# A change to a kernel

A Trainium2 kernel in Tile. Each change is traced through the code before it is run; then its result is given, and at the end why.

## The inputs

From the reference program:

~~~python
D_MODEL = 1024
BATCH = 1
SEQ = 256
DEPTH = 2
PLE_DIM = 256
D_FF = 2816
NORM_EPS = 1e-6
NEG_INF = -1e30
NUM_BUCKETS = 32
MAX_DISTANCE = 128
A_HEADS = 4
A_HEAD_DIM = 64
A_QBLOCK = 128
B_HEADS = 8
B_GROUPS = 2
B_REP = B_HEADS // B_GROUPS
B_HEAD_DIM = 64
B_CMP_LEN = 32
B_CMP_STRIDE = 16
B_CMP_HIDDEN = 256
B_SEL_BLOCK = 64
B_SEL_TOPK = 16
B_WINDOW = 512
B_QBLOCK = 64
B_SEL_FORCE = 1e6
C_HEADS = 8
C_GROUPS = 2
C_REP = C_HEADS // C_GROUPS
C_HEAD_DIM = 64
C_WINDOW = 128
C_QBLOCK = 128
A_WIDTH = A_HEADS * 2 * A_HEAD_DIM
B_WIDTH = B_HEADS * B_HEAD_DIM
B_KV = B_GROUPS * B_HEAD_DIM
C_WIDTH = C_HEADS * C_HEAD_DIM
C_KV = C_GROUPS * C_HEAD_DIM
N_BIAS_HEADS = A_HEADS + B_HEADS + C_HEADS
IN_SPLITS = (A_WIDTH, A_WIDTH, A_WIDTH,
             B_WIDTH, B_KV, B_KV, B_KV, B_KV, B_KV, B_KV, 3 * B_HEADS,
             C_WIDTH, C_KV, C_KV,
             D_MODEL, D_MODEL, D_MODEL)
kernel_name = "hybrid_diff_nsa_swa_macaron_trunk"
def setup_inputs(seed: int = 0) -> dict:
    key = jax.random.key(seed)
    ks = jax.random.split(key, 20)
    def nrm(k, shape, scale):
        return jax.random.normal(k, shape, jnp.float32) * scale
    return {
        'x': nrm(ks[0], (BATCH, SEQ, D_MODEL), 1.0),
        'p': nrm(ks[1], (DEPTH, BATCH, SEQ, PLE_DIM), 1.0),
        'norm_g': 1.0 + nrm(ks[2], (DEPTH, 4, D_MODEL), 0.05),
        'ffn1_wi': nrm(ks[3], (DEPTH, D_MODEL, 2 * D_FF), D_MODEL ** -0.5),
        'ffn1_wo': nrm(ks[4], (DEPTH, D_FF, D_MODEL), D_FF ** -0.5),
        'w_in': nrm(ks[5], (DEPTH, D_MODEL, D_IN), D_MODEL ** -0.5),
        'diff_lambda': nrm(ks[6], (DEPTH, 4, A_HEAD_DIM), 0.1),
        'diff_subln': 1.0 + nrm(ks[7], (DEPTH, 2 * A_HEAD_DIM), 0.05),
        'nsa_cmp_pos': nrm(ks[8], (DEPTH, 2, B_CMP_LEN, B_HEAD_DIM), 0.1),
        'nsa_cmp_w1': nrm(ks[9], (DEPTH, 2, B_CMP_LEN * B_HEAD_DIM, B_CMP_HIDDEN), (B_CMP_LEN * B_HEAD_DIM) ** -0.5),
        'nsa_cmp_w2': nrm(ks[10], (DEPTH, 2, B_CMP_HIDDEN, B_HEAD_DIM), B_CMP_HIDDEN ** -0.5),
        'swa_sinks': nrm(ks[11], (DEPTH, C_HEADS), 0.5),
        'w_branch': nrm(ks[12], (DEPTH, 3, A_WIDTH, D_MODEL), A_WIDTH ** -0.5),
        'w_out': nrm(ks[13], (DEPTH, D_MODEL, D_MODEL), D_MODEL ** -0.5),
        'ffn2_wi': nrm(ks[14], (DEPTH, D_MODEL, 2 * D_FF), D_MODEL ** -0.5),
        'ffn2_wo': nrm(ks[15], (DEPTH, D_FF, D_MODEL), D_FF ** -0.5),
        'w_ple': nrm(ks[16], (DEPTH, PLE_DIM, D_MODEL), PLE_DIM ** -0.5),
        'w_ple_gate': nrm(ks[17], (DEPTH, D_MODEL, D_MODEL), D_MODEL ** -0.5),
        'rel_bias': nrm(ks[18], (NUM_BUCKETS, N_BIAS_HEADS), 0.5),
        'final_norm': 1.0 + nrm(ks[19], (D_MODEL,), 0.05),
    }
def setup_inputs(seed=0):
    import zlib
    import numpy as np
    out = dict(_drawn_inputs(seed))
    spreads = {}
    factors = {'nsa_cmp_pos': 3.125, 'swa_sinks': 6.608}
    for name, (base, spread) in spreads.items():
        noise = np.random.default_rng([zlib.crc32(name.encode()), seed]).standard_normal(out[name].shape)
        drawn = base * np.exp(spread * noise) if base else spread * noise
        out[name] = jnp.asarray(drawn.astype(out[name].dtype))
    for name, factor in factors.items():
        out[name] = (out[name] * factor).astype(out[name].dtype)
    return out
~~~

## The kernel

This version passes the check below. Parts that the changes do not touch are left out, as marked.

~~~python
import math
from contextlib import ExitStack
import numpy as np
import concourse.bass as bass
import concourse.tile as tile
from concourse import mybir
from concourse._compat import with_exitstack
F32 = mybir.dt.float32
F32R = mybir.dt.float32r
U16 = mybir.dt.uint16
AF = mybir.ActivationFunctionType
ALU = mybir.AluOpType
AX = mybir.AxisListType
D, SEQ, DEPTH = 1024, 256, 2
# ... lines 15 to 17 left out
NT = SEQ // 128
NK = D // 128
NF = DFF // 128
FG = DFF // 256
BUCKETS, MAXDIST = 32, 128
NB = 20
REV = 384
SUB = 1024
SKEW = 8
AHEAD = 2
RAWS = 4
WBUFS = 6
FIRST, LAST = 7, 3
SPLIT = 16
# ... lines 32 to 48 left out
def _in_columns():
    sizes = [512, 512, 512, 512, 128, 128, 128, 128, 128, 128, 24, 512, 128, 128, 1024, 1024, 1024]
    names = "aq ak av bq bkc bvc bks bvs bkw bvw bg cq ck cv ga gb gc".split()
    at, pos = {}, 0
    for n, s in zip(names, sizes):
        at[n] = np.arange(pos, pos + s)
        pos += s
    gates = at["bg"].reshape(2, 2, 2, 3).transpose(3, 0, 2, 1).reshape(-1)
    cols = {
        "A0": np.concatenate([at["aq"][:256], at["ak"][:256]]),
        "A1": np.concatenate([at["aq"][256:], at["ak"][256:]]),
        "A2": at["av"],
        "Bk": np.concatenate([at["bkc"], at["bvc"], at["bks"], at["bkw"]]),
        "Bv": np.concatenate([at["bvs"], at["bvw"], gates]),
        "Bq": at["bq"],
        "Ck": np.concatenate([at["ck"], at["cv"]]),
        "Cq": at["cq"],
    }
    for b in "abc":
        for c in range(2):
            cols[f"g{b}{c}"] = at["g" + b][512 * c:512 * c + 512]
    return cols
def _subs(w, per):
    k, n = w.shape
    return w.reshape(k // (128 * per), per, 128, n).transpose(0, 2, 1, 3).reshape(-1, 128, per * n)
def _stream(i, x):
    cols = _in_columns()
    win = x["w_in"][i]
    def ffn(n, wi, wo):
        for f in range(FG):
            if f == FG - 1:
                w = np.concatenate([wi[:, 256 * f:256 * f + 256], wi[:, DFF + 256 * f:DFF + 256 * f + 256]], 1)
            else:
                o = DFF * (f % 2) + 256 * (f - f % 2)
                w = wi[:, o:o + 512]
            yield f"{n}{f}", _subs(w, 2)
        for c in range(2):
            yield f"{n}o{c}", _subs(wo[:, 512 * c:512 * c + 512], 2)
    def branch(b):
        for c in range(2):
            n = f"g{'abc'[b]}{c}"
            yield n, _subs(win[:, cols[n]], 2)
            yield f"br{b}{c}", _subs(x["w_branch"][i, b][:, 512 * c:512 * c + 512], 2)
# ... lines 92 to 98 stand in the diff
    for c in range(2):
        yield f"wo{c}", _subs(x["w_out"][i][:, 512 * c:512 * c + 512], 2)
    yield from ffn("F", x["ffn2_wi"][i], x["ffn2_wo"][i])
    for c in range(2):
        yield f"pp{c}", _subs(x["w_ple"][i][:, 512 * c:512 * c + 512], 2)
    for c in range(2):
        yield f"pg{c}", _subs(x["w_ple_gate"][i][:, 512 * c:512 * c + 512], 2)
def _layout(x):
    cols = _in_columns()
    xt = x["x"].reshape(NT, 128, NK, 128).transpose(0, 3, 2, 1).reshape(NT, 128, D)
    g = np.concatenate([x["norm_g"].reshape(DEPTH * 4, D), x["final_norm"].reshape(1, D)], 0)
    w2 = x["nsa_cmp_w2"].reshape(DEPTH, 2, 2, 128, 64).transpose(0, 3, 1, 2, 4)
    w2 = np.concatenate([w2[:, :, 0, :, None].repeat(2, 3).reshape(DEPTH, 128, 256),
                         w2[:, :, 1].reshape(DEPTH, 128, 128)], 2)
    pos = x["nsa_cmp_pos"].reshape(DEPTH, 2, 2, 8, 128).transpose(0, 4, 1, 2, 3).reshape(DEPTH, 128, 32)
    sinks = x["swa_sinks"].reshape(DEPTH, 2, 2, 2).transpose(0, 1, 3, 2).reshape(DEPTH, 8)
    return {
        "x": x["x"].reshape(SEQ, D),
        "xt": xt,
        "wbv": np.stack([x["w_in"][i][:, cols["Bv"]].reshape(NK, 128, 280).transpose(1, 0, 2).reshape(128, -1)
                         for i in range(DEPTH)]),
        "w2": w2,
        "pos": pos,
        "pT": x["p"].reshape(DEPTH, SEQ, 2, 128).transpose(0, 3, 2, 1).reshape(DEPTH, 128, 2 * SEQ),
        "ngt": g.reshape(-1, NK, 128).transpose(2, 0, 1).reshape(128, -1),
        "gfin": x["final_norm"].reshape(1, D),
        "lamp": x["diff_lambda"].reshape(DEPTH, 256),
        "subln": x["diff_subln"].T,
        "sinks": sinks,
        "relb": x["rel_bias"][:, _head_order()],
    }
def _constants():
    u = np.arange(REV)
    dist = u - 127
    n = np.maximum(dist, 0)
    nf = np.maximum(n, 1).astype(np.float32)
    big = 16 + (np.log(nf / np.float32(16)) / np.float32(math.log(MAXDIST / 16)) * np.float32(16)).astype(np.int32)
    bucket = np.where(n < 16, n, np.minimum(big, BUCKETS - 1))
    onehot = (bucket[None, :] == np.arange(BUCKETS)[:, None]).astype(np.float32)
    dead = np.zeros((NB, REV), np.float32)
    dead[:, dist < 0] = NEG
    dead[12:, dist >= 128] = NEG
    ql, t, m = np.arange(128)[:, None, None], np.arange(2)[None, :, None], np.arange(16)[None, None, :]
# ... lines 142 to 151 stand in the diff
    for name, parts in (("late", LATE), ("kept", KEPT)):
        rows = [host.pop(n) for n, _ in parts]
        host[name] = np.concatenate([np.concatenate([r, np.zeros((128 - len(r), r.shape[1]), np.float32)], 0) for r in rows], 1)
    return host
class Flow:
    def __init__(self):
        self.lanes = {}
    def start(self, side, pace, lane=0):
        self.lanes.setdefault(lane, [[], 0.0])[0].append((side, pace))
        return side
    def step(self, lane):
        if next(lane[0][0][0], self) is self:
            lane[0].pop(0)
    def tick(self):
        for lane in self.lanes.values():
            if lane[0]:
                lane[1] += lane[0][0][1]
                while lane[1] >= 1.0 and lane[0]:
                    lane[1] -= 1.0
                    self.step(lane)
    def join(self, side, ready=lambda: False):
        while not ready() and any(s is side for lane in self.lanes.values() for s, _ in lane[0]):
# ... lines 174 to 177 left out
def trunk(ctx: ExitStack, tc: tile.TileContext, a: dict, out: bass.AP, index: list):
    nc = tc.nc
    PS = bass.MemoryType.PSUM
    flow = Flow()
    base = ctx.enter_context(tc.tile_pool(name="base", bufs=1))
    psum = ctx.enter_context(tc.tile_pool(name="psum", bufs=1, space=PS))
    dram = ctx.enter_context(tc.tile_pool(name="dram", bufs=1, space=bass.MemoryType.DRAM))
    def bank(tag, bufs, name):
        return psum.tile([128, 512], F32, tag=tag, bufs=bufs, name=name)
    def mm_bank(name):
        return bank("mm", 2, name)
    wide = [True, 0]
    def product_bank(name):
        wide[1] += 1
        return bank("s" if wide[0] and wide[1] % 4 >= 2 else "mm", 2, name)
    def tp_bank(name):
        return bank("tp", 3, name)
    def y_bank(name):
        return bank("y", 1, name)
    def blk(name):
        return base.tile([128, 2, NK, 128], F32R, tag="blk", bufs=6, name=name)
    def stage(name="stage"):
        return base.tile([128, 512], F32, tag="stage", bufs=4, name=name)
    def sub(o, x, y):
        nc.vector.tensor_tensor(o, x, y, op=ALU.subtract)
    def split(hi, lo, src, scale=None):
        if scale is None:
            nc.scalar.activation(hi, src, AF.Copy)
            sub(lo, src, hi.bitcast(F32))
        else:
            nc.scalar.activation(hi, src, AF.Copy, scale=scale)
            nc.vector.scalar_tensor_tensor(lo, src, scale, hi.bitcast(F32), op0=ALU.mult, op1=ALU.subtract)
    def mul3(ps, xh, xl, wh, wl, start, stop, **kw):
        nc.tensor.matmul(ps, xh, wh, start=start, stop=False, **kw)
        nc.tensor.matmul(ps, xh, wl, start=False, stop=False, **kw)
        nc.tensor.matmul(ps, xl, wh, start=False, stop=stop, **kw)
    def transposes(ps, srcs):
        w = srcs[0].shape[-1]
# ... lines 216 to 222 stand in the diff
            self.tiles, self.at = [None] * len(pieces), [None] * len(pieces)
            if push:
                for j in range(len(pieces)):
                    self.push(j)
# ... lines 227 to 232 stand in the diff
            hi, lo = self.tiles[j]
            s = slice((k % self.per) * self.width, (k % self.per + 1) * self.width)
            return hi[:, s], lo[:, s]
    fetched, between = [0], []
    def fetch(n):
        while fetched[0] < min(n, len(queue)):
            queue[fetched[0]]()
            fetched[0] += 1
    class Seven:
        def __init__(self, i, src, count, then, x, y, held):
            self.i, self.src, self.count, self.then = i, src, count, then
            self.x, self.y, self.held = x, y, held
            self.raw, self.tiles, self.at = {}, {}, {}
            self.following = None
        def parts(self, area):
            return [area[:, SUB * j:SUB * j + SUB] for j in range(self.count)]
        def begin(self):
            f, first = self.src["12"]
            p, y = where[self.i, f][0] + first, self.y()
            self.held.dma_start(y.rearrange("p (j n) -> p j n", j=self.count),
                                a["wst"][p:p + self.count].rearrange("j p n -> p j n"))
            self.raw["12"] = self.parts(y)
        def push(self, n):
            self.at[n] = len(queue)
            queue.append(lambda: self.make(n))
        def fill(self, n):
            f, first = self.src[n]
            self.raw[n] = []
            for j in range(self.count):
                raw = base.tile([128, SUB], F32, tag="raw", bufs=RAWS, name="raw")
                nc.sync.dma_start(raw, a["wst"][where[self.i, f][0] + first + j])
                self.raw[n].append(raw)
# ... lines 265 to 269 left out
        def make(self, n):
# ... lines 271 to 275 left out
            self.tiles[n] = []
            for raw in self.raw[n]:
                hi = base.tile([128, SUB], F32R, tag="wh", bufs=WBUFS, name="wh")
                lo = base.tile([128, SUB], F32R, tag="wl", bufs=WBUFS, name="wl")
                split(hi, lo, raw)
                self.tiles[n].append((hi, lo))
            if n in self.then:
                self.minus(*self.then[n])
            if n == "t3" and self.following:
                self.following.begin()
        def __call__(self, n):
            fetch(self.at[n] + AHEAD + 1)
            return [(hi[:, o:o + 512], lo[:, o:o + 512]) for hi, lo in self.tiles[n] for o in (0, 512)]
    def load(src, n, parts=1, apart=False):
        raw = base.tile([128, SUB], F32, tag="raw", bufs=RAWS, name="raw")
        if apart:
            both = base.tile([128, 2, SUB], F32R, tag="blk", bufs=6, name="wb")
            hi, lo = both[:, 0], both[:, 1]
        else:
            hi = base.tile([128, SUB], F32R, tag="wh", bufs=WBUFS, name="wh")
            lo = base.tile([128, SUB], F32R, tag="wl", bufs=WBUFS, name="wl")
        for p in range(parts):
            s = slice(p * n // parts, (p + 1) * n // parts)
            nc.sync.dma_start(raw[:, s], src[:, s])
            split(hi[:, s], lo[:, s], raw[:, s])
# ... lines 301 to 306 stand in the diff
        pos += c
    def streamed(i, name, width, push=True, apart=()):
        p, c = where[i, name]
        return Weights(width, [(a["wst"][p + j], SUB) for j in range(c)], SUB // width, push, apart)
    def last_product(lhs, nk, done, name, w):
        def run():
            for t, s in ((0, slice(0, 512)), (1, slice(0, 256)), (1, slice(256, 512))):
                ps = mm_bank(f"{name}{t}")[:, s]
                for k in range(nk):
                    wh, wl = w(k)
                    xh, xl = lhs(t, k)
                    mul3(ps, xh, xl, wh[:, s], wl[:, s], k == 0, k == nk - 1)
                done(t, ps, s)
        return run
    def product(lhs, nk, done, name, w, skew=SKEW):
        def run():
            ps = [None] * NT
            for step in range(nk + skew):
                for t, k in ((0, step), (1, step - skew)):
                    if 0 <= k < nk:
                        wh, wl = w(k)
# ... lines 328 to 330 left out
                        mul3(ps[t][:, :w.width], xh, xl, wh, wl, k == 0, k == nk - 1)
# ... lines 332 to 334 left out
                        flow.tick()
        return run
    class Norm:
        def __init__(self, row):
            self.row = row
            self.stat = [stats[:, row, t, :] for t in range(NT)]
            self.T = [None] * NT
            self.kept = None
        def keep(self):
            self.kept = base.tile([128, NT, NK, 128], F32, tag="blk", bufs=6, name="xg")
        def turned(self, t, k, src, pin=False):
            if self.T[t] is None:
                self.T[t] = blk("nT")
            T, n = self.T[t], src.shape[-1] // 128
            g = ngt[:, self.row, k:k + n]
            if self.row % 2 == 0 and self.row < 4 * DEPTH:
                if self.kept is None:
                    self.keep()
                scaled = self.kept[:, t, k:k + n, :]
            else:
                scaled = stage("scaled")[:, :128 * n].rearrange("p (m q) -> p m q", q=128)
            ins = [nc.vector.tensor_tensor(scaled, src.rearrange("p (m q) -> p m q", q=128), g[:, :, None].to_broadcast([128, n, 128]), op=ALU.mult),
# ... lines 357 to 361 left out
        def turn_late(self, t):
# ... lines 363 to 369 left out
            flow.start(side(), 1.0, ("nt", t))
# ... lines 371 to 392 left out
    def residual(norm, c, scale, final=False):
        s = slice(512 * c, 512 * c + 512)
# ... lines 395 to 406 left out
    def residual_last(norm, scale):
        def done(t, x, s):
            o = slice(512 + s.start, 512 + s.stop)
            st = norm.stat[t]
            add = nc.vector.scalar_tensor_tensor(h[:, t, o], x, scale(t), h[:, t, o], op0=ALU.mult, op1=ALU.add)
            if put_off:
                tc.keep_in_program_order(add)
                put_off.pop()()
# ... lines 415 to 418 left out
            if s.stop < 512:
# ... lines 420 to 424 left out
                put_off.append(rest)
# ... lines 426 to 435 left out
    def finish(t, start, stop):
        if not last:
            last.append(base.tile([128, SUB], F32, tag="raw", bufs=RAWS, name="gfin"))
            nc.sync.dma_start(last[0], rows(a["gfin"], [[1, D]]))
            last.append(base.tile([128, NT, D], F32, tag="blk", bufs=6, name="hg"))
# ... lines 441 to 444 left out
    def finished(t, extra, r):
# ... lines 446 to 448 left out
        o = slice(512 + extra, 1024)
        nc.vector.scalar_tensor_tensor(y[1][:, extra:], h[:, t, o], r, gfin[:, o], op0=ALU.mult, op1=ALU.mult)
        if extra:
            nc.vector.tensor_scalar(y[1][:, :extra], hg[:, t, 512:512 + extra], r, None, op0=ALU.mult)
        for k, queue in enumerate((nc.scalar, nc.sync)):
            queue.dma_start(out[t * 128:(t + 1) * 128, 512 * k:512 * k + 512], y[k])
    def halves(x):
        return x.bitcast(U16).rearrange("p (n w) -> p n w", w=2)
    def turn_by_dma(pool, src, m):
# ... lines 458 to 460 left out
        nc.scalar.activation(cut.rearrange("p (w n) -> p w n", w=2), halves(src)[:, :128 * m].rearrange("p n w -> p w n"), AF.Copy)
        nc.sync.dma_start(flip, cut, transpose=True)
        def collect(late, whole=None):
            whole = stage("whole") if whole is None else whole
# ... lines 465 to 472 left out
    def ffn(i, n, norm, after, aside=None):
        pool = None
        gT, held, pending, now = [None] * NT, {}, [[] for _ in range(NT)], [0]
        sums, spare, whole4 = {}, [], []
# ... lines 477 to 482 left out
        def collect(t, upto=0):
            for entry in [e for e in pending[t] if e[1] <= upto or e[0] <= now[0]]:
                pending[t].remove(entry)
                _, first, m, whole = entry
                kept = None
                if first == SPLIT:
                    if not whole4:
                        whole4.append(base.tile([128, NT, 4, 128], F32, tag="blk", bufs=6, name="gw"))
                    kept = whole4[0][:, t].rearrange("p k q -> p (k q)")
# ... lines 492 to 508 left out
        def combine():
            xs = norm.kept
            both = [blk("xs") for _ in range(2)]
# ... lines 512 to 527 left out
        def area(m):
            def get():
                while len(spare) <= m:
                    spare.append(base.tile([128, 2 * SUB], F32, tag="blk", bufs=6, name="xy"[len(spare)]))
# ... lines 532 to 609 left out
        def lines():
# ... lines 611 to 618 left out
            def weights(fb, fa):
                src = {f"{r + 1}{c + 1}": (f"{n}{f}", 2 * r) for r in range(2) for c, f in enumerate((fa, fb))}
# ... lines 621 to 626 left out
            at, line, w = [0, 0], [None] * 2, [None] * 2
# ... lines 628 to 641 left out
        def outer():
# ... lines 643 to 645 left out
            def half(m):
                def get():
                    if not area:
                        area.append(base.tile([128, 2, SUB], F32, tag="blk", bufs=6, name="xy"))
                    return area[0][:, m]
                return get
            src = {f"{r + 1}{c + 1}": (f"{n}o{c}", SPLIT // 2 + r) for r in range(2) for c in range(2)}
# ... lines 653 to 688 left out
            def extra(name):
# ... lines 690 to 765 left out
    def attention(i, norm, after):
# ... lines 767 to 775 left out
        def heads(name):
            return blk(name).rearrange("p x (k t) q -> p x k (t q)", k=4)
        def toT(dst, t, blocks, srcs):
# ... lines 779 to 781 left out
            ts = slice(t * 128, (t + 1) * 128)
            split(dst[:, 0, blocks, ts], dst[:, 1, blocks, ts], v)
        turning = []
        def late_T(name, dst, t, n, sb):
            if name not in TURNS:
                return toT(dst, t, slice(0, n), [sb[:, 128 * k:128 * k + 128] for k in range(n)])
            collect = turn_by_dma(pool, sb, n)
            def side():
                for _ in range(QWAIT):
                    yield
                ts = slice(t * 128, (t + 1) * 128)
                split(dst[:, 0, :n, ts], dst[:, 1, :n, ts], collect(name in ON_DVE))
                yield
            turning.append(flow.start(side(), 1.0, ("qt", name, t)))
        def turned_all():
            while turning:
                flow.join(turning.pop(0))
        def scores(name, q, qb, t, key):
            ps = [psum.tile([128, 2, 256], F32, tag="s", bufs=2, name=name) for _ in range(2)]
            for m in range(2):
                for x, y in ((0, 0), (0, 1), (1, 0)):
                    for par in range(2):
                        r = slice(64 * par, 64 * par + 64)
# ... lines 805 to 813 left out
        def softmax(p, ps, bias, sink=None):
            n = len(ps)
            st = pool.tile([128, 32], F32, tag="st", bufs=4, name="st")
            for j in range(n):
                low = 3.0e38 if sink is None else sink[:, j:j + 1]
# ... lines 819 to 824 left out
        def turned(blocks):
# ... lines 826 to 829 left out
            split(T[:, 0, :n], T[:, 1, :n], ps[:, :n * 128].rearrange("p (j q) -> p j q", q=128))
            return T
        def pipelined(units, first, second):
            last = None
            for u in list(units) + [None]:
                if u is not None:
                    state = yield from first(u)
                if last is not None:
                    yield from second(*last)
                last = None if u is None else (u, state)
# ... lines 840 to 855 left out
        def done_av(t, ps):
            if t == 0:
                va[0] = blk("va").rearrange("p x (t k) e -> p x t (k e)", t=2)
            split(va[0][:, 0, t], va[0][:, 1, t], ps, norm.r(t))
        def attend_a():
# ... lines 861 to 879 left out
            def second(u, p):
# ... lines 881 to 884 left out
                for x in range(2):
                    o, hd = slice(x * 128, x * 128 + 128), slice((2 * m + x) * 128, (2 * m + x + 1) * 128)
# ... lines 887 to 891 left out
                for x in range(2):
                    o = slice(x * 128, x * 128 + 128)
# ... lines 894 to 903 left out
                split(yA[t][:, 0, 2 * m:2 * m + 2], yA[t][:, 1, 2 * m:2 * m + 2],
                      ps[:, :256].rearrange("p (k q) -> p k q", k=2), sg[:, i:i + 1])
                yield
            yield from pipelined([(m, t) for m in range(2) for t in range(NT)], first, second)
        kB, qB, vB, half, sig = [None], [None], [None], [None], [None] * NT
        def done_bk(t, ps):
# ... lines 910 to 912 left out
            for c in range(2):
                sb = stage()
                src = ps[:, 256 * c:256 * c + 256].rearrange("p (x d) -> p x d", d=64)
                dst = sb.rearrange("p (x u d) -> p x u d", u=2, d=64)
                nc.scalar.activation(dst[:, :, 0, :], src, AF.Copy, scale=norm.r(t))
                nc.vector.tensor_copy(dst[:, :, 1, :], dst[:, :, 0, :])
                srcs = [sb[:, k * 128:(k + 1) * 128] for k in range(4)]
                if c == 0:
                    c_ps = tp_bank("ct")
                    transposes(c_ps, srcs)
                    v = c_ps.rearrange("p (x m u) -> p x m u", x=4, u=2)
                    for par in range(2):
                        r = slice(64 * par, 64 * par + 64)
# ... lines 926 to 928 left out
        def values(v, ps, scale):
            o = v.rearrange("p g (x d) -> p g x d", x=2)
            split(o[:, :, 0], o[:, :, 1], ps.rearrange("p (g d) -> p g d", d=64), scale)
# ... lines 932 to 936 left out
            sig[t] = pool.tile([128, 24], F32, name=f"sig{t}")
            nc.scalar.activation(sig[t], ps[:, 256:280], AF.Tanh, scale=norm.half(t))
            nc.vector.tensor_scalar(sig[t], sig[t], 0.5, 0.5, op0=ALU.mult, op1=ALU.add)
        def done_q(dst, name):
            def done(t, ps):
                if t == 0:
                    dst[0] = heads(name)
                sb = stage()
                nc.scalar.activation(sb, ps, AF.Copy, scale=norm.eighth(t))
                late_T(name, dst[0], t, 4, sb)
            return done
        w1 = w2 = None
        def second_weights():
            nonlocal w2
            raw = base.tile([128, SUB], F32, tag="raw", bufs=RAWS, name="w2raw")
            nc.sync.dma_start(raw[:, :384], a["w2"][i])
# ... lines 953 to 962 stand in the diff
                    nc.vector.tensor_tensor(
# ... lines 964 to 988 stand in the diff
            nc.vector.tensor_scalar(gl, gl, 0.044715, 1.0, op0=ALU.mult, op1=ALU.add)
            nc.vector.tensor_tensor(gl, gl, g_ps, op=ALU.mult)
            yield
            nc.scalar.activation(gl, gl, AF.Tanh, scale=math.sqrt(2.0 / math.pi))
            nc.vector.tensor_scalar(gl, gl, 0.5, 0.5, op0=ALU.mult, op1=ALU.add)
            nc.vector.tensor_tensor(gl, gl, g_ps, op=ALU.mult)
            yield
            hid = pool.tile([128, 2, 128], F32R, name="hid")
            split(hid[:, 0], hid[:, 1], gl)
            yield
            yield
            w2h, w2l = w2[:, 0], w2[:, 1]
            k_ps = tp_bank("kc")
            for f in range(2):
                s, n = slice(128 * f, 128 * f + 128), slice(32 * f, 32 * f + 32)
                mul3(k_ps[:, :32], w2h[:, s], w2l[:, s], hid[:, 0, n], hid[:, 1, n], f == 0, f == 1)
            kbd = pool.tile([128, 2, 32], F32, name="kbd")
# ... lines 1006 to 1010 left out
            split(kt[:, 0], kt[:, 1], kbd)
            yield
            v_ps = tp_bank("vc")
            rows_ = base.tile([128, 2, 2, 128], F32R, tag="stage", bufs=4, name="rows")
# ... lines 1015 to 1020 left out
            for f in range(2):
                s = slice(256 + 64 * f, 320 + 64 * f)
# ... lines 1023 to 1028 left out
            for t in range(NT):
                yield from attend_cmp(t)
# ... lines 1031 to 1033 left out
        def gather(y, y_ps, g):
# ... lines 1035 to 1037 left out
            for par in range(2):
                r = slice(64 * par, 64 * par + 64)
                nc.vector.tensor_tensor(tmp[r], tmp[r], y_ps[r, 256 * par:256 * par + 256], op=ALU.add)
            v = tmp.rearrange("p (m q) -> p m q", m=2)
            split(y[:, 0, 2 * g:2 * g + 2, :], y[:, 1, 2 * g:2 * g + 2, :], v)
        yB, pcT, readyB = [None] * NT, {}, [0] * NT
        def attend_cmp(t):
# ... lines 1045 to 1062 left out
            nc.vector.tensor_tensor(p, p, cmask[:, None, t, :].to_broadcast([128, 8, 16]), op=ALU.mult)
# ... lines 1064 to 1069 left out
        def own(t, g):
            o = stage("own").rearrange("p (j q) -> p j q", j=4)
            nc.vector.tensor_tensor(o, pcT[t][:, None, :].to_broadcast([128, 4, 128]),
                                    hmask[:, 4 * g:4 * g + 4, None].to_broadcast([128, 4, 128]), op=ALU.mult)
            T = pool.tile([128, 2, 4, 128], F32R, tag="pT", bufs=3, name="pcT")
            split(T[:, 0], T[:, 1], o)
            return T
        def attend_b():
# ... lines 1078 to 1112 left out
            def second(u, p):
                g, t, ss = u
                if yB[t] is None:
                    yB[t] = y_tile("yB")
                if ss[0] == 0:
                    y_ps[g, t] = bank("s", 2, "yb") if g == t == 1 else y_bank("yb")
# ... lines 1119 to 1125 left out
                if ss[-1] == 1:
                    while t not in pcT:
# ... lines 1128 to 1135 left out
            yield from pipelined([(g, t, ss) for t, sets in ((0, [(0, 1)]), (1, [(0,), (1,)])) for g in range(2) for ss in sets], first, second)
        kC, qC, vC, yC = [None], [None], [None], [None] * NT
        def done_ck(t, ps):
# ... lines 1139 to 1142 left out
            src = ps[:, :128].rearrange("p (x d) -> p x d", d=64)
            dst = sb[:, :256].rearrange("p (x u d) -> p x u d", u=2, d=64)
            nc.scalar.activation(dst[:, :, 0, :], src, AF.Copy, scale=norm.r(t))
# ... lines 1146 to 1148 left out
        def attend_c():
# ... lines 1150 to 1152 left out
            def first(u):
# ... lines 1154 to 1160 left out
                sink = nsink[:, i, 4 * g:4 * g + 4]
# ... lines 1162 to 1184 left out
            yield from pipelined([(g, t) for g in range(2) for t in range(NT)], first, second)
        def branch(b, yT, side, last=False):
            def parts(c):
                th = [None] * NT
                s = slice(512 * c, 512 * c + 512)
# ... lines 1190 to 1192 left out
                def mix(t, ps):
# ... lines 1194 to 1198 left out
                    if last:
                        if c == 0:
                            mT[t] = blk("mT")
                        ps = tp_bank("mt")
                        transposes(ps, [merged[t][:, 512 * c + 128 * k:512 * c + 128 * k + 128] for k in range(4)])
                        split(mT[t][:, 0, 4 * c:4 * c + 4, :], mT[t][:, 1, 4 * c:4 * c + 4, :],
                              ps.rearrange("p (k q) -> p k q", k=4), 0.5)
                return gate, mix
            def gated(c, done):
                return product(norm.lhs, NK, done, "gate", streamed(i, f"g{'abc'[b]}{c}", 512))
            def mixed(c, done):
                return product(lambda t, k: (yT[t][:, 0, k, :], yT[t][:, 1, k, :]), 4, done, "br", streamed(i, f"br{b}{c}", 512), 4)
            both = [parts(c) for c in range(2)]
            if last:
                yield gated(0, both[0][0])
                wg = streamed(i, f"g{'abc'[b]}1", 512)
                gate_ps = [None] * NT
                def gates(t, ks):
                    for k in ks:
# ... lines 1218 to 1220 left out
                        flow.tick()
                    if ks[-1] == NK - 1:
                        with tc.high_priority(offset=150):
                            both[1][0](t, gate_ps[t])
                yield lambda: gates(0, range(NK))
                yield lambda: gates(1, range(NK - LEFT))
                ws = [streamed(i, f"br{b}{c}", 512) for c in range(2)]
                def tile(t):
                    for c in range(2):
                        ps = bank("mm" if t == 0 or c else "s", 2, f"br{t}")
                        for k in range(4):
                            wh, wl = ws[c](k)
                            mul3(ps, yT[t][:, 0, k, :], yT[t][:, 1, k, :], wh, wl, k == 0, k == 3)
                            flow.tick()
                        with tc.high_priority(offset=150):
                            both[c][1](t, ps)
                yield lambda: flow.join(sides[side], lambda: readyB[0] == 2)
                yield lambda: tile(0)
                yield lambda: flow.join(sides[side])
                yield lambda: gates(1, range(NK - LEFT, NK))
                yield lambda: tile(1)
            else:
                for c in range(2):
                    yield gated(c, both[c][0])
                    if c == 0:
                        yield lambda: flow.join(sides[side])
                    yield mixed(c, both[c][1])
        mT = [None] * NT
        def project(name, done, width=512):
            return product(norm.lhs, NK, done, name, streamed(i, name, width))
        yield begin
        yield project("A0", done_a(0))
        yield project("A1", done_a(1))
        yield project("A2", done_av)
        sides = {}
        def start(name, side, pace, lane=0):
            sides[name] = flow.start(side, pace, lane)
        yield turned_all
        yield lambda: start("a", attend_a(), PACE_A)
        yield project("Ck", done_ck, 256)
        yield project("Cq", done_q(qC, "qC"))
# ... lines 1262 to 1278 stand in the diff
        done = [after(c) for c in range(2)]
        ws = [streamed(i, f"wo{c}", 512, apart=APART[c]) for c in range(2)]
        def out():
            ps = {}
            for c, t, ks in ((0, 0, range(NK)), (1, 0, range(2)), (0, 1, range(NK)), (1, 0, range(2, NK)), (1, 1, range(NK))):
                for k in ks:
                    if k == 0:
                        ps[c, t] = product_bank(f"wo{t}")
                    mul3(ps[c, t], mT[t][:, 0, k, :], mT[t][:, 1, k, :], *ws[c](k), k == 0, k == NK - 1)
                    flow.tick()
                if ks[-1] == NK - 1:
                    with tc.high_priority(offset=150):
                        done[c](t, ps[c, t])
        yield out
    def ple(i, norm, after):
        pT = pp = None
        def begin():
            nonlocal pT, pp
            raw = base.tile([128, SUB], F32, tag="raw", bufs=RAWS, name="praw")
            nc.sync.dma_start(raw[:, :2 * SEQ], a["pT"][i])
            pT = base.tile([128, 2, 2, SEQ], F32R, tag="blk", bufs=6, name="pT")
            split(pT[:, 0], pT[:, 1], raw[:, :2 * SEQ].rearrange("p (k q) -> p k q", k=2))
            pp = base.tile([128, NT, D], F32, tag="blk", bufs=6, name="pp")
        def plain(s):
            return lambda t, ps: nc.scalar.activation(pp[:, t, s], ps, AF.Copy)
        def gate(s, add):
            def done(t, ps, o=slice(0, 512)):
                th = stage("th")[:, o]
                p = slice(s.start + o.start, s.start + o.stop)
# ... lines 1308 to 1314 left out
        last_layer = i == DEPTH - 1
        yield begin
        for c in range(2):
            yield product(lambda t, k: (pT[:, 0, k, t * 128:(t + 1) * 128], pT[:, 1, k, t * 128:(t + 1) * 128]), 2,
                          plain(slice(512 * c, 512 * c + 512)), "pp", streamed(i, f"pp{c}", 512), 2)
        for c in range(2):
            make = last_product if c and last_layer else product
            yield make(norm.lhs, NK, gate(slice(512 * c, 512 * c + 512), after(c)), "pg", streamed(i, f"pg{c}", 512))
    ngt = base.tile([128, 4 * DEPTH + 1, NK], F32, name="ngt")
    stats = base.tile([128, 4 * DEPTH + 1, NT, 8], F32, name="stats")
    h = base.tile([128, NT, D], F32, name="h")
    ident = base.tile([128, 128], F32, name="ident")
    small = base.tile([128, 8], F32, name="small")
    mhalf, nlam, sg = small[:, :4], small[:, 4:4 + DEPTH], small[:, 4 + DEPTH:4 + 2 * DEPTH]
    kept = base.tile([128, sum(n for _, n in KEPT)], F32, name="kept")
    def columns(x, parts):
        at = 0
# ... lines 1332 to 1339 stand in the diff
    def rows(src, steps):
        return bass.AP(tensor=src.tensor, offset=src.offset, ap=[[0, 128]] + steps)
    def read_band(b, first, queue=nc.sync):
        ap = table[:, :]
        queue.dma_start(b, bass.AP(tensor=ap.tensor, offset=ap.offset + first * REV, ap=[[1, 128], [REV, 4], [1, 256]]))
    def back(b, n, step=1):
        return bass.AP(tensor=b.tensor, offset=b.offset + step * (n - 1), ap=list(b.ap)[:-1] + [[-step, n]])
    def fetched_late(queue, *args):
        tc.keep_in_program_order(queue.dma_start(*args))
    def setup(pool):
        late = pool.tile([128, sum(n for _, n in LATE)], F32, name="late")
        fetched_late(nc.sync, late, a["late"])
        fetched_late(nc.sync, kept, a["kept"])
        lamp, subln, onehot, dead, relb = columns(late, LATE)
        lamp = lamp.rearrange("p (l n) -> p l n", l=DEPTH)
        onehot, dead, relb = onehot[:32], dead[:NB], relb[:32]
        yield
        tb_ps = mm_bank("tb")
        nc.tensor.matmul(tb_ps[:NB, :REV], relb, onehot, start=True, stop=True)
        tb = dead
        nc.vector.tensor_tensor(tb, tb_ps[:NB, :REV], dead, op=ALU.add)
        nc.gpsimd.dma_start(table[0, :].rearrange("(n u) -> n u", n=NB), tb)
        nc.gpsimd.memset(cbias, NEG)
        nc.vector.tensor_scalar(nsink, nsink, -1.0, None, op0=ALU.mult)
# ... lines 1364 to 1369 left out
        for i in range(DEPTH):
# ... lines 1371 to 1376 left out
        for g in range(2):
            b = pool.tile([128, 4, 256], F32, tag="band", bufs=2, name="band")
            read_band(b, 4 + 4 * g, nc.gpsimd)
            bands.append(b.rearrange("p (par pr) c -> p par pr c", par=2))
# ... lines 1381 to 1388 left out
    def phase(name):
        while opened:
            opened.pop().close()
        stack = ExitStack()
        opened.append(stack)
        current[:] = [stack.enter_context(tc.tile_pool(name=name, bufs=1, reuse_waits="tile"))]
        return current[0]
    norms = [Norm(n) for n in range(4 * DEPTH + 1)]
    work = []
    for i in range(DEPTH):
# ... lines 1399 to 1402 left out
        work += ple(i, n[3], lambda c, n=n, i=i: residual_last(n[4], lambda t: 0.5) if c and i == DEPTH - 1
                    else residual(n[4], c, lambda t: 0.5, i == DEPTH - 1))
    nc.scalar.dma_start(ngt, a["ngt"].rearrange("p (n k) -> p n k", k=NK))
    nc.vector.memset(mhalf, -0.5)
    idle = base.tile([128, 512], F32R, tag="stage", bufs=4, name="idle")
    nc.vector.memset(idle.bitcast(F32), 0.0)
    nc.scalar.activation(nlam, mhalf[:, :DEPTH], AF.Silu)
# ... lines 1410 to 1413 left out
    xt = base.tile([128, NT, D], F32, tag="blk", bufs=6, name="xt")
    def opening(t, k):
        nc.sync.dma_start(xt[:, t, 128 * k:128 * k + 512], a["xt"][t][:, 128 * k:128 * k + 512])
        rest = k
        if k == t == 0:
            norms[0].turned(t, k, xt[:, t, 128 * k:128 * k + 128])
            rest += 1
            between.append(lambda: norms[0].turned(t, rest, xt[:, t, 128 * rest:128 * k + 512], True))
# ... lines 1422 to 1424 left out
    fetch(1)
    opening(1, 0)
    fetch(2)
    opening(0, 4)
    fetch(3)
    opening(1, 4)
    fetch(4)
    def tokens_in():
        for t in range(NT):
            nc.sync.dma_start(h[:, t, :], a["x"][t * 128:(t + 1) * 128, :])
        nc.sync.dma_start(ident, a["ident"])
# ... lines 1436 to 1441 left out
    while opened:
        opened.pop().close()
def kernel(**inputs):
    import concourse.bacc as bacc
    from concourse.bass_utils import run_bass_kernel_spmd
    x = {k: np.asarray(v) for k, v in inputs.items()}
    stream = [(i, n, s) for i in range(DEPTH) for n, s in _stream(i, x)]
    index = [(i, n, len(s)) for i, n, s in stream]
    host = {**_layout(x), "wst": np.concatenate([s for _, _, s in stream], 0), **_constants()}
    host = {n: np.ascontiguousarray(v) for n, v in _packed(host).items()}
    nc = bacc.Bacc("TRN2", target_bir_lowering=False, num_devices=1)
    arrays, aps = {}, {}
    for n, v in host.items():
        arrays[f"in_{n}"] = v
        aps[n] = nc.dram_tensor(f"in_{n}", v.shape, mybir.dt.from_np(v.dtype), kind="ExternalInput").ap()
# ... lines 1457 to 1460 left out
    return r.results[0]["out_y"].reshape(1, SEQ, D)
~~~

## The check

Each version is built for the chip and then run in the instruction-level simulator with its race detector on. The run must end, and the outputs must be finite and agree with the reference within bounds. A version can fail by a data race, a semaphore race, a deadlock, NaN or inf, wrong values, a read of memory that it has not written, or a refusal by the build. The simulator fills memory that was never written with NaN and refuses most reads of bytes that still belong to an earlier tile. Tile gives a tile its slot at its first write; tiles of one tag take their slots in the order in which the code first writes them, while other ready work may be reordered; a deadlock over slots is found when the kernel is built.

## Change 1, to the kernel above

~~~diff
--- before.py
+++ after.py
@@ -92,7 +92,7 @@
     yield from ffn("f", x["ffn1_wi"][i], x["ffn1_wo"][i])
     for n in ("A0", "A1", "A2", "Ck", "Cq", "Bk", "Bq"):
         yield n, _subs(win[:, cols[n]], SUB // len(cols[n]))
-    yield "w1", np.concatenate([_subs(x["nsa_cmp_w1"][i, kv], 4) for kv in range(2)], 0)
+    yield "w1", _subs(x["nsa_cmp_w1"][i].reshape(2, 16, 128, 256).transpose(1, 0, 2, 3).reshape(-1, 256), 4)
     yield from branch(0)
     yield from branch(2)
     yield from branch(1)
@@ -142,10 +142,9 @@
     cmask = ((128 * t + ql - 16 * m - 31 >= 0) & (m < 15)).astype(np.float32).reshape(128, 32)
     own = np.arange(8)[:, None] == np.array([4 * g + 2 * pr + par for g in range(2) for par in range(2) for pr in range(2)])
     hmask = own.repeat(16, 0).astype(np.float32)
-    return {"onehot": onehot, "dead": dead, "cmask": cmask, "hmask": hmask, "ident": np.eye(128, dtype=np.float32),
-            "fold": np.tile(np.eye(32, dtype=np.float32), (2, 1))}
+    return {"onehot": onehot, "dead": dead, "cmask": cmask, "hmask": hmask, "ident": np.eye(128, dtype=np.float32)}
 LATE = [("lamp", 512), ("subln", DEPTH), ("onehot", REV), ("dead", REV), ("relb", NB)]
-KEPT = [("cmask", 32), ("hmask", 8), ("fold", 32), ("sinks", 8 * DEPTH)]
+KEPT = [("cmask", 32), ("hmask", 8), ("sinks", 8 * DEPTH)]
 def _packed(host):
     host["lamp"] = np.broadcast_to(host["lamp"].reshape(1, -1), (128, 512))
     host["sinks"] = np.broadcast_to(host["sinks"].reshape(1, -1), (128, 8 * DEPTH))
@@ -216,7 +215,7 @@
         for k, s in enumerate(srcs):
             p = s.shape[0]
             nc.tensor.transpose(ps[:w, k * p:(k + 1) * p], s, ident[:p, :p])
-    queue = []
+    queue, extra = [], []
     class Weights:
         def __init__(self, width, pieces, per, push=True, apart=()):
             self.width, self.per, self.pieces, self.apart = width, per, pieces, apart
@@ -227,6 +226,8 @@
         def push(self, j):
             self.at[j] = len(queue)
             queue.append(lambda: self.tiles.__setitem__(j, load(*self.pieces[j], 2 if self.at[j] < 2 else 1, j in self.apart)))
+            if extra and j % 1 == 0:
+                extra.pop(0)()
         def __call__(self, k):
             j = k // self.per
             fetch(self.at[j] + AHEAD + 1)
@@ -301,6 +302,23 @@
             if between:
                 between.pop()()
         return hi, lo
+    class Whole:
+        def __init__(self, i, name):
+            p, c = where[i, name]
+            self.src = [a["wst"][p + j] for j in range(c)]
+            self.tiles, self.at = [None] * c, [None] * c
+            extra.extend(lambda j=j: self.push(j) for j in range(c))
+        def push(self, j):
+            self.at[j] = len(queue)
+            queue.append(lambda: self.load(j))
+        def load(self, j):
+            self.tiles[j] = base.tile([128, SUB], F32, tag=("wh", "wl")[j % 2], bufs=WBUFS, name="w1")
+            nc.sync.dma_start(self.tiles[j], self.src[j])
+        def ready(self, j, lag):
+            return self.at[j] is not None and fetched[0] >= self.at[j] + lag
+        def __call__(self, j):
+            fetch(self.at[j] + 1)
+            return self.tiles[j]
     where, pos = {}, 0
     for i, n, c in index:
         where[i, n] = (pos, c)
@@ -953,10 +971,11 @@
             w2 = pool.tile([128, 2, 384], F32R, name="w2")
             split(w2[:, 0], w2[:, 1], raw[:, :384])
         kc, vc, c_sb = [None], [None], [None]
-        def compress():
+        def compressing():
             pos = pool.tile([128, 2, 2, 8], F32, name="pos")
             nc.sync.dma_start(pos, a["pos"][i].rearrange("p (v s j) -> p v s j", v=2, s=2))
-            e = pool.tile([128, 2, 2, 8, 32], F32, tag="p", bufs=3, name="e")
+            e = base.tile([128, 2, 2, 8, 32], F32, tag="blk", bufs=6, name="e")
+            yield
             nc.vector.memset(e[:, :, 1, :, 31:32], 0.0)
             for kv in range(2):
                 for s in range(2):
@@ -964,25 +983,27 @@
                         e[:, kv, s, :, 0:32 - s],
                         half[0][:, 2 * kv:2 * kv + 2, :].rearrange("p g (n j) -> p j (g n)", j=8)[:, :, s:],
                         pos[:, kv, s, :, None].to_broadcast([128, 8, 32 - s]), op=ALU.add)
-            es = base.tile([128, 2, 2, 8, 2, 32], F32R, tag="blk", bufs=6, name="es")
-            ev = es.rearrange("p a b c x n -> p (a b c) x n")
-            split(ev[:, :, 0], ev[:, :, 1], e.rearrange("p a b c n -> p (a b c) n"))
-            c_ps = mm_bank("cmp")
-            for kv in range(2):
-                for k in range(16):
-                    both = es[:, kv, k // 8, k % 8].rearrange("p x n -> p (x n)")
-                    wh, wl = w1(16 * kv + k)
-                    o = c_ps[:64, kv * 256:(kv + 1) * 256]
-                    nc.tensor.matmul(o, both, wh, start=k == 0, stop=False)
-                    nc.tensor.matmul(o, both, wl, start=False, stop=k == 15)
-                    flow.tick()
-            c_sb[0] = pool.tile([128, 512], F32, name="c_sb")
-            nc.vector.tensor_copy(c_sb[0][:64], c_ps[:64])
+                yield
+            c_ps = bank("tp", 3, "cmp")
+            for j in range(8):
+                while not w1.ready(j, 3):
+                    yield
+                w = w1(j)
+                for x in range(4):
+                    k, kv = 2 * j + x // 2, x % 2
+                    q = 32 * (2 * (k % 2) + kv)
+                    nc.tensor.matmul(c_ps[q:q + 32, :256], e[:, kv, k // 8, k % 8], w[:, 256 * x:256 * x + 256], start=j == 0, stop=j == 7)
+                yield
+            c_sb[0] = pool.tile([128, 256], F32, name="c_sb")
+            nc.vector.tensor_copy(c_sb[0], c_ps[:, :256])
         def compressed():
+            yield from compressing()
             yield
             g_ps = tp_bank("gl")[:, :128]
-            for k in range(4):
-                nc.tensor.matmul(g_ps[:, 32 * k:32 * k + 32], c_sb[0][:64, 128 * k:128 * k + 128], fold, start=True, stop=True)
+            for f in range(2):
+                for x in range(2):
+                    nc.tensor.matmul(g_ps.rearrange("p (v f n) -> p v f n", v=2, f=2)[:, :, f], c_sb[0][:, 128 * f:128 * f + 128],
+                                     ident[:, 64 * x:64 * x + 64].rearrange("p (v n) -> p v n", v=2), start=x == 0, stop=x == 1)
             yield
             gl = pool.tile([128, 128], F32, name="gl")
             nc.scalar.activation(gl, g_ps, AF.Square)
@@ -1262,17 +1283,16 @@
         yield project("Bk", done_bk)
         yield turned_all
         yield lambda: start("c", attend_c(), PACE_C)
+        w1 = Whole(i, "w1")
+        yield second_weights
+        yield lambda: start("compressed", compressed(), 1.0, 1)
         wbv = a["wbv"][i]
         yield product(norm.lhs, NK, done_bv, "Bv",
                       Weights(280, [(wbv[:, k * 280:(k + n) * 280], n * 280) for k, n in ((0, 3), (3, 3), (6, 2))], 3))
         yield project("Bq", done_q(qB, "qB"))
         yield from branch(0, yA, "a")
-        yield second_weights
         yield turned_all
         yield lambda: start("b", attend_b(), PACE_B)
-        w1 = streamed(i, "w1", 256)
-        yield compress
-        yield lambda: start("compressed", compressed(), 1.0, 1)
         yield from branch(2, yC, "c")
         yield from branch(1, yB, "b", True)
         yield lambda: wide.__setitem__(slice(0, 2), [True, -1])
@@ -1332,8 +1352,8 @@
         for _, n in parts:
             yield x[:, at:at + n]
             at += n
-    cmask, hmask, fold, nsink = columns(kept, KEPT)
-    cmask, fold = cmask.rearrange("p (t n) -> p t n", t=2), fold[:64]
+    cmask, hmask, nsink = columns(kept, KEPT)
+    cmask = cmask.rearrange("p (t n) -> p t n", t=2)
     nsink = nsink.rearrange("p (d n) -> p d n", d=DEPTH)
     cbias = base.tile([128, NT, 8, 16], F32, name="cbias")
     table = dram.tile([1, NB * REV], F32, name="table")
~~~

### Trace

1. The hunks, in order.
- `_stream`: the rows of `w1` are reordered from (kv, k) to (k, kv), still `_subs(..., 4)`.
- `_constants`, `KEPT`: `fold` is dropped, so `kept` loses 32 columns.
- `queue, extra`: a new list of deferred pushes.
- `Weights.push`: pops one `extra` entry per push.
- `Whole`: DMAs F32 pieces straight into tags `wh` (even j) and `wl` (odd j), `WBUFS` 6.
- `compressing`: becomes a generator, and `e` moves to tag `blk`.
- Matmul loop: fp32 matmuls into four 32-partition slices of one `tp` bank; `c_sb` is [128, 256]; the fold uses `ident` slices and a strided `g_ps`.
- Work list: `w1`, `second_weights` and the start of `compressed` move ahead of `Bv`.
- `columns(kept, KEPT)` unpacks three names.

2. Host layout against the matmul indices. The array (2, 16, 128, 256) transposes to (k, kv, p, n), which is 32 blocks of 128 rows and 8 pieces of [128, 1024]. Piece j, column block x, is block 4j+x, so k = 2j + x//2 and kv = x%2. The loop has `k, kv = 2 * j + x // 2, x % 2`. For j=0 the pairs are (0,0), (0,1), (1,0), (1,1). For j=4, x=2 the pair is k=9, kv=0, reading `e[:, 0, 1, 1]`. For j=7, x=3 it is k=15, kv=1, reading `e[:, 1, 1, 7]`. The indices agree.

3. Names. `ffn` has its own `def extra(name)` and `finished` has a parameter `extra`; both are local, and `Weights.push` resolves to the list in `trunk`. The printed uses of `fold` all go in this diff, and three `KEPT` entries meet three names.

4. Do all eight pushes happen? `Bv` has 3 pieces, `Bq` has 1024/256 = 4, and `ga0` has 4. With `j % 1 == 0` each push pops one entry. With a as the index of Bv0, the queue is Bv0 a, w0 a+1, Bv1 a+2, w1 a+3, Bv2 a+4, w2 a+5, Bq0 a+6, w3 a+7, Bq1 a+8, w4 a+9, Bq2 a+10, w5 a+11, Bq3 a+12, w6 a+13, ga0 a+14, w7 a+15. Every `at[j]` gets set.

5. Do `wh` or `wl` exceed six live tiles? With skew 8, t=0 runs k=0..7 before t=1, so all pieces of a product are live together when t=1 begins. A piece is fetched by `fetch(at + 3)`, and `ready(j, 3)` needs `fetched >= at[j] + 3`.
- Bk, k=6: fetch to a+2. `wh` holds Bk0..3, Bv0, w0, which is 6; `wl` holds 5.
- Bv, k=0: fetch to a+3; the Bk pieces have had their last read. Ticks 1 to 3 issue `pos` and the two kv halves of `e`.
- Bv, k=3: fetch to a+5; tick 4 finds a+4 met and consumes w0.
- Bv, k=6: fetch to a+7. `wh` holds Bv0..2, w2, Bq0 (5); `wl` holds Bv0..2, w1, Bq0 (5). Then w1 is consumed.
- Bq, k=0, 2, 4: fetch to a+9, a+11, a+13, and w2, w3, w4 are consumed in turn. At k=4 `wh` holds Bq0..3, w4 and `wl` holds Bq0..3, w5, 5 each.
- Bq, k=6: fetch to a+15. `wh` holds Bq0..3, w6, ga0 (6); `wl` holds Bq0..3, w5, ga0 (6). Then w5 is consumed.
- ga0, k=0 and k=2: fetch to a+17 and a+19 releases w6 and w7, with the Bq pieces finished.
The peak equals `WBUFS` and never passes it. Each tile is [128, 1024] of 4 bytes, so the slot size is unchanged.

6. Who writes the operands? `half[0]` comes from `done_bk`, and the `Bk` product with both t is issued before the side starts. For `e`, s=0 writes columns 0..31, s=1 writes 0..30, and the memset covers `e[:, :, 1, :, 31:32]`. Each `w` is filled whole by `nc.sync.dma_start(self.tiles[j], self.src[j])`, F32 to F32, with no cast. `ident` was loaded in `tokens_in`. `w2` is written earlier than before and read after the GELU.

7. Are the compress matmuls legal? Both operands are F32 in SBUF on 128 partitions: stationary [128, 32], moving [128, 256]. q = 32·(2·(k%2)+kv) gives 0, 32, 64, 96 for x=0..3. The Trainium skill, "TensorE: Matmul & The Clock Gate", lists those four positions and takes the column tile from the output's start partition. The same page notes an unsupported quadrant 3 in the `xbus_sel` table, yet reports a measured 4×4 packing with 16 tiles. The stated rule admits q=96, and that remains the least certain operand.

8. Do four open groups in one bank clear each other? At j=0 each x issues `start=True`. The Trainium skill, "PSUM — Partial Sum Buffer", says a first matmul clears bits over the bank only on the quadrants it writes, that groups in different quadrants are independent, and that different column tiles may share a bank. Each group owns one quadrant, columns 0..255, with eight matmuls from j=0 to j=7. All use the full 128 rows, so no two row tiles meet. `tensor_copy(c_sb[0], c_ps[:, :256])` reads exactly the written region.

9. The fold. The output element (hidden, v, n) sums `c_sb[p, 128f + hidden] · ident[p, 64x + 32v + n]`, which picks partition 64x+32v+n, the quadrant of parity x and kv=v. x=0 starts and x=1 adds, so even and odd k are summed. The columns are 64v + 32f + n, the same as the old 32·(2kv+f) + n. The start for f=1 clears bits over the bank after the f=0 group has stopped; data stays. Columns 0..127 are all written before `AF.Square` reads them.

10. Slots of `tp` and `blk`. `cmp` holds one of three `tp` banks from Bv k=3 to about ga0 k=3. Of the printed users, `ct` and `mt` write and evacuate within one step, so two banks suffice for them; `gl` is taken only after the copy that frees `cmp`. `e` needs 4096 bytes of an 8192-byte `blk` slot for the same span, beside two `nT` tiles, `qC` and `qB`. The allocations of `kB`, `kC`, `y_tile` and of the attention's `tp` banks are in lines left out, so these totals cannot be formed.

11. Does `attend_cmp` now run before `qB` is written? j=7 is issued on tick 3 of ga0, the copy on tick 4, the fold on tick 5, and at least seven more yields precede `attend_cmp(0)`. `done_q` for t=1 fires at the end of `Bq`, and its split follows either at once or after `QWAIT` ticks, since that lane also advances on `flow.tick()`. `QWAIT`, `TURNS` and the body of `attend_cmp` are left out. The printed lines give a margin of at least a dozen ticks.

12. Removed work. The `es` split, the `mm` bank and the `p`-tag tile go; Tile derived their waits, and nothing printed reads them. SBUF use does not grow: `c_sb` halves and `kept` shrinks.

13. Weighing. No printed line gives a certain fault. The possible ones, by which would be met first: a refusal of the output at partition 96, a slot deadlock on `blk` or `tp` in unseen lines, then an early read of `qB`. The riskiest new access is the matmul into `c_ps[q:q + 32, :256]`, closed by `q = 32 * (2 * (k % 2) + kv)` giving each group its own quadrant with `start=j == 0`. The forecast is a pass.

Verdict before the run: it passes the check (chance of passing: 60 in 100).

### Result

The version passed the check.

## Why change 1 passed

A near version failed with a data race:

~~~text
PsumBankConflict: PSUM bank conflict (core 0): PE WRITE(gl_2900) and the earlier PE WRITE(gl_2900) both use PSUM bank 2, partitions 0-31, and nothing orders them: the earlier instruction is PE instruction #1413 and engine PE is only synchronized with PE instructions through #1406. PSUM collision: two Tensor Engine matmuls from different row tiles (stationary operands at SBUF partitions 0 and 64, tiling mode 64x128) write the same PSUM bank quadrant (partitions 0-127 and 0-127) without ordering. The PE array runs different row tiles of one tiling mode concurrently; on trn2 this is NRT error 1004 (PSUM_COLLISION) at 4 or more fp32 columns per matmul and silently wrong sums at 1-2 columns.
[cut]
~~~

From that version to this one (the hunks that bear on the fault; 2 others are left out):

~~~diff
--- before.py
+++ after.py
@@ -993,5 +992,5 @@
                 for x in range(4):
                     k, kv = 2 * j + x // 2, x % 2
-                    q = 32 * (2 * kv + k % 2)
+                    q = 32 * (2 * (k % 2) + kv)
                     nc.tensor.matmul(c_ps[q:q + 32, :256], e[:, kv, k // 8, k % 8], w[:, 256 * x:256 * x + 256], start=j == 0, stop=j == 7)
                 yield
@@ -1002,7 +1001,8 @@
             yield
             g_ps = tp_bank("gl")[:, :128]
-            for k in (0, 2, 1, 3):
-                r = slice(64 * (k // 2), 64 * (k // 2) + 64)
-                nc.tensor.matmul(g_ps[:, 32 * k:32 * k + 32], c_sb[0][r, 128 * (k % 2):128 * (k % 2) + 128], fold[r], start=True, stop=True)
+            for f in range(2):
+                for x in range(2):
+                    nc.tensor.matmul(g_ps.rearrange("p (v f n) -> p v f n", v=2, f=2)[:, :, f], c_sb[0][:, 128 * f:128 * f + 128],
+                                     ident[:, 64 * x:64 * x + 64].rearrange("p (v n) -> p v n", v=2), start=x == 0, stop=x == 1)
             yield
             gl = pool.tile([128, 128], F32, name="gl")
~~~

The most fragile place is the fold into the `gl` bank. The near version laid quadrants out as `q = 32 * (2 * kv + k % 2)` and folded with `c_sb[0][r, ...]` as stationary operand, r = 0..63 for k = 0, 1 and 64..127 for k = 2, 3. Order `(0, 2, 1, 3)` alternates these row tiles, and every matmul writes partitions 0-127 of `g_ps`. The message names that: two `WRITE(gl_2900)` in bank 2, stationary operands at partitions 0 and 64, tiling mode 64x128. Which k pair is meant is not stated; likely k=0, then k=2.

The rule comes from the Trainium skill, "PSUM — Partial Sum Buffer", and the message agrees: different row tiles may not write one bank at once (error 1004 at 4 or more columns; here 32), while different column tiles may.

This version contracts over all 128 partitions, `c_sb[0][:, 128 * f:128 * f + 128]` against `ident[:, 64 * x:64 * x + 64]`, so one row tile issues all four matmuls. `q = 32 * (2 * (k % 2) + kv)` lets x select parity and v select kv. The original kernel was protected by always reading `c_sb[0][:64]`. The compress groups sharing `cmp` differ only in column tile. Behaviour on the chip: not run.

The trace in hindsight. Step 11 miscounts: the printed lines show six yields after the fold on tick 5, not at least seven, so by them `attend_cmp(0)` could start on tick 11 of `ga0`, and a margin of a dozen ticks is not shown. Steps 8 and 9 decided it, but the row-tile check was applied only to `c_ps` in step 8; step 9 settled the fold's values and written-bits without noting that its full 128-partition operands keep `gl` free of the conflict. Steps 6 (`half[0]` written in `done_bk`), 10 and 11 rested on left-out lines. The pass settles, for the build and simulator, the output at partition 96, the `blk` and `tp` slot totals, and the timing of the `qB` read; partition 96 on the chip is not run.

To carry over. When a change packs several matmuls into one PSUM bank, check the start partition and row count of every stationary operand: outputs may differ by column tile, but operands of one tiling mode from different row tiles (such as partitions 0 and 64) that write the same bank quadrant need separate banks, an ordering between their writes, one common start partition, or a full 128-row contraction.
